# A change to a kernel

A Trainium2 kernel in Tile. Each change is traced through the code before it is run; then its result is given, and at the end why.

## The inputs

From the reference program:

~~~python
D_MODEL = 1024
BATCH = 1
SEQ = 1024
DEPTH = 1
MIX_WIDTH = D_MODEL
CONV_WIDTH = MIX_WIDTH // 2
CONV_GROUPS = 8
CONV_K = 3
RET_WIDTH = MIX_WIDTH - CONV_WIDTH
RET_HEADS = 4
RET_HEAD_DIM = RET_WIDTH // RET_HEADS
RET_CHUNK = 128
ROPE_BASE = 10000.0
D_FF = 4 * D_MODEL
NORM_EPS = 1e-6
IN_COLS = 3 * CONV_WIDTH + 4 * RET_WIDTH
kernel_name = "hymba_conv_retention_hybrid"
_drawn_inputs = setup_inputs
def setup_inputs(seed: int = 0) -> dict:
    key = jax.random.key(seed)
    ks = jax.random.split(key, 11)
    f32 = jnp.float32
    x = jax.random.normal(ks[0], (BATCH, SEQ, D_MODEL), f32)
    norm1_g = 1.0 + 0.05 * jax.random.normal(ks[1], (D_MODEL,), f32)
    w_in = jax.random.normal(ks[2], (D_MODEL, IN_COLS), f32) * D_MODEL ** -0.5
    conv_w = jax.random.normal(ks[3], (CONV_K, CONV_WIDTH), f32) * CONV_K ** -0.5
    conv_norm_g = 1.0 + 0.05 * jax.random.normal(ks[4], (CONV_WIDTH,), f32)
    ret_norm_g = 1.0 + 0.05 * jax.random.normal(ks[5], (RET_WIDTH,), f32)
    w_out = jax.random.normal(ks[6], (MIX_WIDTH, D_MODEL), f32) * MIX_WIDTH ** -0.5
    norm2_g = 1.0 + 0.05 * jax.random.normal(ks[7], (D_MODEL,), f32)
    w_up = jax.random.normal(ks[8], (D_MODEL, D_FF), f32) * D_MODEL ** -0.5
    w_down = jax.random.normal(ks[9], (D_FF, D_MODEL), f32) * D_FF ** -0.5
    final_norm_g = 1.0 + 0.05 * jax.random.normal(ks[10], (D_MODEL,), f32)
    return {"x": x, "norm1_g": norm1_g, "w_in": w_in, "conv_w": conv_w,
            "conv_norm_g": conv_norm_g, "ret_norm_g": ret_norm_g, "w_out": w_out,
            "norm2_g": norm2_g, "w_up": w_up, "w_down": w_down,
            "final_norm_g": final_norm_g}
def setup_inputs(seed=0):
    import zlib
    import numpy as np
    out = dict(_drawn_inputs(seed))
    spreads = {}
    factors = {'ret_norm_g': 3.195, 'conv_norm_g': 2.812}
    for name, (base, spread) in spreads.items():
        noise = np.random.default_rng([zlib.crc32(name.encode()), seed]).standard_normal(out[name].shape)
        drawn = base * np.exp(spread * noise) if base else spread * noise
        out[name] = __import__('jax').numpy.asarray(drawn.astype(out[name].dtype))
    for name, factor in factors.items():
        out[name] = (out[name] * factor).astype(out[name].dtype)
    return out
~~~

## The kernel

This version passes the check below.

~~~python
from contextlib import ExitStack
import numpy as np
import concourse.bass as bass
import concourse.tile as tile
from concourse import mybir
from concourse.masks import make_identity
from concourse._compat import with_exitstack
F32 = mybir.dt.float32
F32R = mybir.dt.float32r
AF = mybir.ActivationFunctionType
ALU = mybir.AluOpType
PSUM = bass.MemoryType.PSUM
P = 128
D = 1024
T = 1024
H = 512
KT = D // P
FF = 4096
NH = 4
NC_ = T // P
NBLK = FF // D
EPS = 1e-6
G1, G2, GF, CW, CG, RG = 0, 8, 16, 24, 36, 40
NSMALL = 44
IN_ORDER = [12, 13, 16, 17, 14, 15, 18, 19] + list(range(12)) + [20, 21, 22, 23]
@with_exitstack
def hybrid_layer(
    ctx: ExitStack,
    tc: tile.TileContext,
    xT: bass.AP,
    w_in: bass.AP,
    w_v: bass.AP,
    w_out: bass.AP,
    w_up: bass.AP,
    w_down: bass.AP,
    small: bass.AP,
    rope: bass.AP,
    decay: bass.AP,
    zeta: bass.AP,
    outT: bass.AP,
):
    nc = tc.nc
    act, dve, pool = nc.scalar, nc.vector, nc.gpsimd
    gammas = [1.0 - 2.0 ** (-5.0 - h) for h in range(NH)]
    cp = ctx.enter_context(tc.tile_pool(name="cp", bufs=1))
    big = ctx.enter_context(tc.tile_pool(name="big", bufs=40))
    wp = ctx.enter_context(tc.tile_pool(name="wp", bufs=2))
    tp = ctx.enter_context(tc.tile_pool(name="tp", bufs=5))
    pm = ctx.enter_context(tc.tile_pool(name="pm", bufs=4, space=PSUM))
    pr = ctx.enter_context(tc.tile_pool(name="pr", bufs=4, space=PSUM))
    mixer = ctx.enter_context(ExitStack())
    xp = mixer.enter_context(tc.tile_pool(name="xp", bufs=1))
    ctx.enter_context(tc.manual_schedule())
    n_ = [0]
    def nm(s):
        n_[0] += 1
        return f"{s}{n_[0]}"
    def unit(dt=F32, s="u"):
        return big.tile([P, T], dt, tag="u", name=nm(s))
    def tmp():
        return tp.tile([P, H], F32, tag="t", name=nm("t"))
    def whole(tag):
        return cp.tile([P, T], F32, tag=tag, name=nm(tag))
    def bank(pool_=None):
        return (pool_ or pm).tile([P, H], F32, tag="b", name=nm("b"))
    def f32(ap):
        return ap.bitcast(F32)
    hs = [slice(0, H), slice(H, T)]
    sm = cp.tile([P, NSMALL], F32, name="sm")
    nc.sync.dma_start(sm, small)
    xt = [unit(s="xt") for _ in range(KT)]
    wv = [unit(s="wv") for _ in range(KT // 2)]
    for k in range(KT):
        nc.sync.dma_start(xt[k][:, hs[0]], xT[k * P : (k + 1) * P, hs[0]])
        nc.sync.dma_start(wv[k // 2][:, hs[k % 2]], w_v[k * P : (k + 1) * P, :])
    for k in range(KT):
        nc.sync.dma_start(xt[k][:, hs[1]], xT[k * P : (k + 1) * P, hs[1]])
    stream = [w_in[f] for f in IN_ORDER] + [w_out[i] for i in range(KT)]
    for b in range(NBLK):
        stream += [w_up[b * KT + f] for f in range(KT)]
        stream += [w_down[b, i] for i in range(KT)]
    raws, parts = [], []
    def fetch_w():
        if stream:
            raw = wp.tile([P, KT, P], F32, tag="wr", name=nm("wr"))
            nc.sync.dma_start(raw, stream.pop(0))
            raws.append(raw)
    def split_w(raw, hi, lo):
        for c in (slice(0, 4), slice(4, 8)):
            act.copy(hi[:, c, :], raw[:, c, :])
            dve.tensor_sub(lo[:, c, :], raw[:, c, :], f32(hi[:, c, :]))
    def prepare_w():
        if raws:
            if len(stream) + len(raws) < KT - 1:
                hi = unit(F32R, "wdh").rearrange("p (a b) -> p a b", b=P)
                lo = unit(F32R, "wdl").rearrange("p (a b) -> p a b", b=P)
            else:
                hi = wp.tile([P, KT, P], F32R, tag="wh", name=nm("wh"))
                lo = wp.tile([P, KT, P], F32R, tag="wl", name=nm("wl"))
            split_w(raws.pop(0), hi, lo)
            parts.append((hi, lo))
            fetch_w()
    fetch_w()
    fetch_w()
    ones = cp.tile([P, P], F32, name="ones")
    dve.memset(ones, 1.0)
    onesr = cp.tile([P, P], F32R, name="onesr")
    dve.tensor_copy(onesr, ones)
    eps = cp.tile([P, 1], F32, name="eps")
    dve.memset(eps, EPS)
    blk = xp.tile([P, P], F32, name="blk")
    dve.memset(blk, 0.0)
    dve.memset(blk[0:64, 0:64], 1.0)
    dve.memset(blk[64:128, 64:128], 1.0)
    blkr = xp.tile([P, P], F32R, name="blkr")
    dve.tensor_copy(blkr, blk)
    ident = xp.tile([P, P], F32, name="ident")
    make_identity(nc, ident)
    def split_scaled(src, g, sl, hi, lo):
        act.activation(hi[:, sl], src[:, sl], AF.Copy, scale=g)
        dve.scalar_tensor_tensor(
            lo[:, sl], src[:, sl], g, f32(hi[:, sl]), ALU.mult, ALU.subtract
        )
    def add_square(ssq, src, sl, first):
        if first:
            act.square(ssq[:, sl], src[:, sl])
        else:
            t = tmp()
            n = sl.stop - sl.start
            act.square(t[:, :n], src[:, sl])
            pool.tensor_add(ssq[:, sl], ssq[:, sl], t[:, :n])
    uh = [unit(F32R, "uh") for _ in range(KT)]
    ul = [unit(F32R, "ul") for _ in range(KT)]
    vh = [unit(F32R, "vh") for _ in range(KT // 2)]
    vl = [unit(F32R, "vl") for _ in range(KT // 2)]
    ssq = whole("ssq")
    R = whole("R")
    for half, sl in enumerate(hs):
        for k in range(KT):
            split_scaled(xt[k], sm[:, G1 + k : G1 + k + 1], sl, uh[k], ul[k])
            if half == 0:
                vs = hs[k % 2]
                act.copy(vh[k // 2][:, vs], wv[k // 2][:, vs])
                dve.tensor_sub(vl[k // 2][:, vs], wv[k // 2][:, vs], f32(vh[k // 2][:, vs]))
            add_square(ssq, xt[k], sl, k == 0)
    prepare_w()
    dec = xp.tile([P, NH, P], F32, name="dec")
    nc.sync.dma_start(dec, decay)
    zxt = xp.tile([P, NH], F32, name="zxt")
    nc.sync.dma_start(zxt, zeta)
    ropes = [unit(s="rope") for _ in range(6)]
    for i, t in enumerate(ropes):
        nc.sync.dma_start(t, rope[i])
    def rnorm_tokens(ssq_, sl, R, pool_=pr):
        n = sl.stop - sl.start
        b = bank(pool_)
        nc.tensor.matmul(b[:, :n], ones, ssq_[:, sl], start=True, stop=True)
        t = tmp()
        act.activation(t[:, :n], b[:, :n], AF.Sqrt, bias=eps, scale=1.0 / D)
        dve.reciprocal(R[:, sl], t[:, :n])
    v = [unit(s="v") for _ in range(NC_ // 2)]
    rtok = cp.tile([P, NC_], F32, name="rtok")
    zr = xp.tile([P, NH, NC_], F32, name="zr")
    for half in range(2):
        vb = [bank(pr if half else pm) for _ in range(4)]
        for k in range(KT):
            vs = hs[k % 2]
            for a, b in ((uh, vh), (uh, vl), (ul, vh)):
                for i in range(4):
                    tsl = slice((half * 4 + i) * P, (half * 4 + i + 1) * P)
                    nc.tensor.matmul(
                        vb[i],
                        a[k][:, tsl],
                        b[k // 2][:, vs],
                        start=(k == 0 and a is uh and b is vh),
                        stop=(k == KT - 1 and a is ul),
                    )
            if half == 1 and k == 3:
                for sl in hs:
                    rnorm_tokens(ssq, sl, R, pm)
                for i in (0, 1, 4, 5, 2, 3):
                    pool.tensor_mul(ropes[i], ropes[i], R)
                for c, sl in ((0, hs[0]), (4, hs[1])):
                    t = tmp().rearrange("p (a b) -> p a b", b=P)
                    dve.tensor_mul(
                        t,
                        R[:, sl].rearrange("p (a b) -> p a b", b=P),
                        ident[:, None, :].to_broadcast([P, 4, P]),
                    )
                    dve.reduce_sum(rtok[:, c : c + 4], t, axis=mybir.AxisListType.X)
                for h in range(NH):
                    dve.tensor_scalar_mul(zr[:, h, :], rtok, zxt[:, h : h + 1])
        for i in range(4):
            c = half * 4 + i
            act.copy(v[c // 2][:, hs[c % 2]], vb[i])
    prepare_w()
    def project(w, rh, rl, segs=hs, korder=range(KT), mid={}):
        hi, lo = w
        out = [bank() for _ in segs]
        ks = list(korder)
        for n, k in enumerate(ks):
            if n in mid:
                mid[n]()
            for j, (a, r) in enumerate(((hi, rh), (hi, rl), (lo, rh))):
                for b, sl in zip(out, segs):
                    nc.tensor.matmul(
                        b[:, : sl.stop - sl.start],
                        a[:, k, :],
                        r[k][:, sl],
                        start=(n == 0 and j == 0),
                        stop=(n == len(ks) - 1 and j == 2),
                    )
        return out
    y_h = [None] * KT
    y_l = [None] * KT
    asked, begun, ending, y_ends = [], [], [], []
    def begin():
        while asked and 2 * len(begun) + len(ending) < 4:
            y, w, inv_n, done = asked.pop(0)
            sq = tmp()
            sh, slo = (xp.tile([P, H], F32R, tag="s", name=nm("s"), bufs=4) for _ in range(2))
            act.square(sq, y)
            act.copy(sh, sq)
            dve.tensor_sub(slo, sq, f32(sh))
            begun.append((w, sh, slo, inv_n, done))
    def sums():
        for w, sh, slo, inv_n, done in begun:
            b = bank(pr)
            nc.tensor.matmul(b, w, sh, start=True, stop=False)
            nc.tensor.matmul(b, w, slo, start=False, stop=True)
            rt = xp.tile([P, H], F32, tag="s", name=nm("r"), bufs=4)
            act.activation(rt, b, AF.Sqrt, bias=eps, scale=inv_n)
            ending.append((rt, done))
        begun.clear()
    def end():
        for rt, done in ending:
            dve.reciprocal(rt, rt)
        for rt, done in ending:
            done(rt)
        end_y()
        ending.clear()
    def put_y(idx, sl, yn):
        act.copy(y_h[idx][:, sl], yn)
        y_ends.append((y_l[idx][:, sl], yn, y_h[idx][:, sl]))
    def end_y():
        for lo, yn, hi in y_ends:
            dve.tensor_sub(lo, yn, f32(hi))
        y_ends.clear()
    def new_y(idx):
        if y_h[idx] is None:
            y_h[idx], y_l[idx] = unit(F32R, "yh"), unit(F32R, "yl")
    steps = []
    def step():
        while steps:
            try:
                next(steps[0])
                break
            except StopIteration:
                steps.pop(0)
    def tile_in(evac, more=False):
        z = project(parts.pop(0), uh, ul, mid={4: step, 7: sums} if more else {7: sums})
        prepare_w()
        evac(z)
        step()
        begin()
        end()
    def rot_tiles(ct, st):
        ac, as_ = unit(s="ac"), unit(s="as")
        def evac_a(A):
            for half, sl in enumerate(hs):
                dve.tensor_mul(ac[:, sl], A[half], ct[:, sl])
                dve.tensor_mul(as_[:, sl], A[half], st[:, sl])
        tile_in(evac_a, True)
        q = [unit(s="q") for _ in range(2)]
        def evac(B):
            for half, sl in enumerate(hs):
                t2, t3 = tmp(), tmp()
                dve.tensor_mul(t2, B[half], st[:, sl])
                dve.tensor_mul(t3, B[half], ct[:, sl])
                lo_, up_ = slice(0, 64), slice(64, 128)
                pool.tensor_sub(q[0][lo_, sl], ac[lo_, sl], t2[lo_])
                dve.tensor_sub(q[1][lo_, sl], ac[up_, sl], t2[up_])
                dve.tensor_add(q[0][up_, sl], t3[lo_], as_[lo_, sl])
                pool.tensor_add(q[1][up_, sl], t3[up_], as_[up_, sl])
        tile_in(evac, True)
        return q
    o_n = {}
    def gate_tile(h):
        g = unit(s="g")
        def evac(z):
            new_y(4 + h)
            t = [tmp(), tmp()]
            for half, sl in enumerate(hs):
                dve.tensor_mul(t[half], z[half], R[:, sl])
                act.activation(g[:, sl], t[half], AF.Silu)
            for half, sl in enumerate(hs):
                dve.scalar_tensor_tensor(
                    t[half], g[:, sl], sm[:, RG + h : RG + h + 1], o_n[h][:, sl],
                    ALU.mult, ALU.mult,
                )
                put_y(4 + h, sl, t[half])
            end_y()
        tile_in(evac)
    def retention(p, q, k):
        h0 = 2 * p
        S = None
        pend = None
        o = [unit(s="o") for _ in range(2)]
        for c in range(NC_ + 1):
            new = None
            if c < NC_:
                sl = slice(c * P, (c + 1) * P)
                bs = bank(pr)
                for j in range(2):
                    nc.tensor.matmul(
                        bs[:, j * P : (j + 1) * P], k[j][:, sl], q[j][:, sl], start=True, stop=True
                    )
                kz = None
                if c < NC_ - 1:
                    bt = bank(pr)
                    for j in range(2):
                        nc.tensor.transpose(bt[:, j * P : (j + 1) * P], k[j][:, sl], ident)
                sc = xp.tile([P, 2 * P], F32, tag="h", name=nm("h"), bufs=4)
                dve.scalar_tensor_tensor(
                    sc, bs[:, : 2 * P], rtok[:, c : c + 1],
                    dec[:, h0 : h0 + 2, :].rearrange("p a b -> p (a b)"), ALU.mult, ALU.mult,
                )
                if c < NC_ - 1:
                    kz = xp.tile([P, 2 * P], F32, tag="h", name=nm("h"), bufs=4)
                    for j in range(2):
                        act.activation(
                            kz[:, j * P : (j + 1) * P],
                            bt[:, j * P : (j + 1) * P],
                            AF.Copy,
                            scale=zr[:, h0 + j, c : c + 1],
                        )
                new = (c, sc, kz)
            if pend is not None:
                pc, sc, kz = pend
                psl = slice(pc * P, (pc + 1) * P)
                vt = v[pc // 2]
                v0 = (pc % 2) * H + h0 * P
                bo = bank(pr)
                for j in range(2):
                    js = slice(j * P, (j + 1) * P)
                    vj = vt[:, v0 + j * P : v0 + (j + 1) * P]
                    nc.tensor.matmul(bo[:, js], vj, sc[:, js], start=True, stop=(S is None))
                    if S is not None:
                        nc.tensor.matmul(bo[:, js], S[:, js], q[j][:, psl], start=False, stop=True)
                if kz is not None:
                    bk = bank(pr)
                    for j in range(2):
                        js = slice(j * P, (j + 1) * P)
                        vj = vt[:, v0 + j * P : v0 + (j + 1) * P]
                        nc.tensor.matmul(bk[:, js], kz[:, js], vj, start=True, stop=True)
                for j in range(2):
                    act.copy(o[j][:, psl], bo[:, j * P : (j + 1) * P])
                if kz is not None:
                    Sn = xp.tile([P, 2 * P], F32, tag="S", name=nm("S"), bufs=2)
                    if S is None:
                        dve.tensor_copy(Sn, bk[:, : 2 * P])
                    else:
                        for j in range(2):
                            js = slice(j * P, (j + 1) * P)
                            dve.scalar_tensor_tensor(
                                Sn[:, js], S[:, js], gammas[h0 + j] ** P, bk[:, js], ALU.mult, ALU.add
                            )
                    S = Sn
                if pc % 4 == 3:
                    half = pc // 4
                    for j in range(2):
                        def done(rt, j=j, half=half):
                            pool.tensor_mul(o[j][:, hs[half]], o[j][:, hs[half]], rt)
                            o_n[h0 + j] = o[j]
                        asked.append((o[j][:, hs[half]], onesr, 1.0 / P, done))
            pend = new
            yield
    def conv_tiles(i):
        a, cv = unit(s="a"), unit(s="cv")
        w = [sm[:, CW + 3 * i + j : CW + 3 * i + j + 1] for j in range(3)]
        def evac_c(z):
            for half, sl in enumerate(hs):
                dve.tensor_mul(a[:, sl], z[half], R[:, sl])
        def evac_h(z):
            for half, sl in enumerate(hs):
                t = tmp()
                dve.tensor_mul(t, z[half], R[:, sl])
                pool.tensor_mul(a[:, sl], a[:, sl], t)
            for sl in hs:
                act.activation(cv[:, sl], a[:, sl], AF.Copy, scale=w[2])
                for j in (1, 2):
                    to = slice(max(sl.start, j), sl.stop)
                    dve.scalar_tensor_tensor(
                        cv[:, to], a[:, to.start - j : to.stop - j], w[2 - j], cv[:, to],
                        ALU.mult, ALU.add,
                    )
        def evac_b(z):
            new_y(i)
            for half, sl in enumerate(hs):
                t = tmp()
                dve.tensor_mul(t, z[half], R[:, sl])
                pool.tensor_mul(a[:, sl], t, cv[:, sl])
                def done(rt, sl=sl):
                    yn = tmp()
                    dve.scalar_tensor_tensor(
                        yn, a[:, sl], sm[:, CG + i : CG + i + 1], rt, ALU.mult, ALU.mult
                    )
                    put_y(i, sl, yn)
                asked.append((a[:, sl], blkr, 1.0 / 64, done))
        for evac in (evac_c, evac_h, evac_b):
            tile_in(evac)
    q0 = rot_tiles(ropes[0], ropes[1])
    k0 = rot_tiles(ropes[4], ropes[5])
    steps.append(retention(0, q0, k0))
    q1 = rot_tiles(ropes[2], ropes[3])
    k1 = rot_tiles(ropes[4], ropes[5])
    steps.append(retention(1, q1, k1))
    for i in range(4):
        conv_tiles(i)
    for h in range(NH):
        gate_tile(h)
    assert not (steps and next(steps[0], 1) is None) and not asked and not begun
    x2 = [unit(s="x2") for _ in range(KT)]
    for i in range(KT):
        nc.sync.dma_start(x2[i], xT[i * P : (i + 1) * P, :])
    u2h = [unit(F32R, "u2h") for _ in range(KT)]
    u2l = [unit(F32R, "u2l") for _ in range(KT)]
    ssq2 = whole("ssq")
    for i in range(KT):
        z = project(parts.pop(0), y_h, y_l)
        for half, sl in enumerate(hs):
            dve.tensor_add(x2[i][:, sl], x2[i][:, sl], z[half])
            split_scaled(x2[i], sm[:, G2 + i : G2 + i + 1], sl, u2h[i], u2l[i])
            add_square(ssq2, x2[i], sl, i == 0)
        prepare_w()
    R2 = whole("R")
    mixer.close()
    def second_norm():
        for sl in hs:
            rnorm_tokens(ssq2, sl, R2)
    for b in range(NBLK):
        hh, hl = [], []
        for f in range(KT):
            z = project(parts.pop(0), u2h, u2l, mid={6: second_norm} if b == 0 and f == 0 else {})
            prepare_w()
            th, tl = unit(F32R, "hh"), unit(F32R, "hl")
            for half, sl in enumerate(hs):
                a = tmp()
                act.activation(a, z[half], AF.Relu)
                pool.tensor_mul(a, a, R2[:, sl])
                s = tmp()
                act.square(s, a)
                dve.tensor_copy(th[:, sl], s)
                dve.tensor_sub(tl[:, sl], s, f32(th[:, sl]))
            hh.append(th)
            hl.append(tl)
        if b < NBLK - 1:
            for i in range(KT):
                z = project(parts.pop(0), hh, hl)
                for half, sl in enumerate(hs):
                    dve.tensor_add(x2[i][:, sl], x2[i][:, sl], z[half])
                prepare_w()
    wd = []
    R3, ssq3 = whole("R"), whole("ssq")
    def finish(sl):
        rnorm_tokens(ssq3, sl, R3)
        for i in range(KT):
            dve.scalar_tensor_tensor(
                x2[i][:, sl], x2[i][:, sl], sm[:, GF + i : GF + i + 1], R3[:, sl],
                ALU.mult, ALU.mult,
            )
            nc.sync.dma_start(outT[i * P : (i + 1) * P, sl], x2[i][:, sl])
    last = None
    for sl in (slice(0, 512), slice(512, 768), slice(768, 1024)):
        n = sl.stop - sl.start
        for i in range(KT):
            if len(wd) == i:
                wd.append(parts.pop(0))
            z = project(wd[i], hh, hl, segs=[sl])[0]
            dve.tensor_add(x2[i][:, sl], x2[i][:, sl], z[:, :n])
            add_square(ssq3, x2[i], sl, i == 0)
            prepare_w()
            if i == 1 and last:
                finish(last)
        last = sl
    finish(last)
def _constants():
    half = P // 2
    inv = np.float32(1) / (10000.0 ** (np.arange(half) / half)).astype(np.float32)
    ang = (np.arange(T, dtype=np.float32)[None, :] * inv[:, None]).astype(np.float64)
    cos, sin = (np.tile(f(ang), (2, 1)) for f in (np.cos, np.sin))
    lg = np.log(1.0 - 2.0 ** (-5.0 - np.arange(NH)))
    i = np.arange(P)
    xi = np.exp(lg[:, None] * (np.arange(T) % P + 1.0)[None])
    xi = [np.repeat(xi[2 * p : 2 * p + 2], half, axis=0) for p in range(2)]
    rope = np.stack([cos * xi[0], sin * xi[0], cos * xi[1], sin * xi[1], cos, sin])
    scale = P**-0.5
    decay = np.where(
        (i[None, :] >= i[:, None])[:, None, :],
        np.exp(lg[None, :] * (-1.0 - i)[:, None])[:, :, None] * scale,
        0.0,
    )
    zeta = np.exp(lg[None, :] * (P - 1.0 - i)[:, None]) * scale
    return [np.ascontiguousarray(a, np.float32) for a in (rope, decay, zeta)]
def kernel(x, norm1_g, w_in, conv_w, conv_norm_g, ret_norm_g, w_out, norm2_g, w_up, w_down,
           final_norm_g):
    import concourse.bacc as bacc
    from concourse.bass_utils import run_bass_kernel_spmd
    def arr(a):
        return np.asarray(a)
    def cols(a, n):
        return arr(a).reshape(n, P).T
    def tiles(w, order):
        w = arr(w)
        return np.stack([w[:, o].reshape(-1, P, P).transpose(1, 0, 2) for o in order])
    wi = arr(w_in)
    r = np.arange(P)
    order = []
    for i in range(4):
        order += [H + i * P + r, 2 * H + i * P + r, i * P + r]
    half = np.arange(64)
    for base in (3 * H, 4 * H):
        for p in range(2):
            for part in range(2):
                order.append(
                    np.concatenate([base + (2 * p + j) * P + part * 64 + half for j in range(2)])
                )
    for i in range(4):
        order.append(6 * H + i * P + r)
    full = [i * P + r for i in range(KT)]
    wd = arr(w_down)
    small = np.concatenate(
        [
            cols(norm1_g, 8),
            cols(norm2_g, 8),
            cols(final_norm_g, 8),
            arr(conv_w).reshape(3, 4, P).transpose(2, 1, 0).reshape(P, 12),
            cols(conv_norm_g, 4),
            cols(ret_norm_g, 4),
        ],
        axis=1,
    )
    rope, decay, zeta = _constants()
    arrays = {
        "xT": arr(x)[0].T,
        "w_in_t": tiles(wi, order),
        "w_v": wi[:, 5 * H : 6 * H],
        "w_out_t": tiles(w_out, full),
        "w_up_t": tiles(w_up, [i * P + r for i in range(FF // P)]),
        "w_down_t": np.stack([tiles(wd[b * D : (b + 1) * D], full) for b in range(FF // D)]),
        "small": small,
        "rope": rope,
        "decay": decay,
        "zeta": zeta,
    }
    arrays = {k: np.ascontiguousarray(a) for k, a in arrays.items()}
    nc = bacc.Bacc(
        "TRN2", target_bir_lowering=False, num_devices=1, dynamic_dma_scratch_size=1024
    )
    args = [
        nc.dram_tensor(k, a.shape, mybir.dt.from_np(a.dtype), kind="ExternalInput").ap()
        for k, a in arrays.items()
    ]
    args.append(nc.dram_tensor("outT", (D, T), F32, kind="ExternalOutput").ap())
    with tile.TileContext(nc) as tc:
        hybrid_layer(tc, *args)
    res = run_bass_kernel_spmd(nc, [arrays], core_ids=[0])
    return np.ascontiguousarray(res.results[0]["outT"].T)[None]
~~~

## The check

Each version is built for the chip and then run in the instruction-level simulator with its race detector on. The run must end, and the outputs must be finite and agree with the reference within bounds. A version can fail by a data race, a semaphore race, a deadlock, NaN or inf, wrong values, a read of memory that it has not written, or a refusal by the build. The simulator fills memory that was never written with NaN and refuses most reads of bytes that still belong to an earlier tile. Tile gives a tile its slot at its first write; tiles of one tag take their slots in the order in which the code first writes them, while other ready work may be reordered; a deadlock over slots is found when the kernel is built.

## Change 1, to the kernel above

~~~diff
--- before.py
+++ after.py
@@ -18,8 +18,11 @@
 FF = 4096
 NH = 4
 NC_ = T // P
-NBLK = FF // D
+HB = 512
+NBLK = FF // HB
+NP_ = FF // (2 * P)
 EPS = 1e-6
+BLOCKS = ("11", "12", "21", "22")
 G1, G2, GF, CW, CG, RG = 0, 8, 16, 24, 36, 40
 NSMALL = 44
 IN_ORDER = [12, 13, 16, 17, 14, 15, 18, 19] + list(range(12)) + [20, 21, 22, 23]
@@ -44,7 +47,8 @@
     gammas = [1.0 - 2.0 ** (-5.0 - h) for h in range(NH)]
     cp = ctx.enter_context(tc.tile_pool(name="cp", bufs=1))
     big = ctx.enter_context(tc.tile_pool(name="big", bufs=40))
-    wp = ctx.enter_context(tc.tile_pool(name="wp", bufs=2))
+    rw = ctx.enter_context(tc.tile_pool(name="rw", bufs=4))
+    wp = ctx.enter_context(tc.tile_pool(name="wp", bufs=4))
     tp = ctx.enter_context(tc.tile_pool(name="tp", bufs=5))
     pm = ctx.enter_context(tc.tile_pool(name="pm", bufs=4, space=PSUM))
     pr = ctx.enter_context(tc.tile_pool(name="pr", bufs=4, space=PSUM))
@@ -59,8 +63,6 @@
         return big.tile([P, T], dt, tag="u", name=nm(s))
     def tmp():
         return tp.tile([P, H], F32, tag="t", name=nm("t"))
-    def whole(tag):
-        return cp.tile([P, T], F32, tag=tag, name=nm(tag))
     def bank(pool_=None):
         return (pool_ or pm).tile([P, H], F32, tag="b", name=nm("b"))
     def f32(ap):
@@ -75,36 +77,52 @@
         nc.sync.dma_start(wv[k // 2][:, hs[k % 2]], w_v[k * P : (k + 1) * P, :])
     for k in range(KT):
         nc.sync.dma_start(xt[k][:, hs[1]], xT[k * P : (k + 1) * P, hs[1]])
-    stream = [w_in[f] for f in IN_ORDER] + [w_out[i] for i in range(KT)]
-    for b in range(NBLK):
-        stream += [w_up[b * KT + f] for f in range(KT)]
-        stream += [w_down[b, i] for i in range(KT)]
-    raws, parts = [], []
-    def fetch_w():
-        if stream:
-            raw = wp.tile([P, KT, P], F32, tag="wr", name=nm("wr"))
-            nc.sync.dma_start(raw, stream.pop(0))
+    feed = []
+    for f in IN_ORDER:
+        feed += [(w_in[f, c], rw) for c in range(2)]
+    for half in range(2):
+        for i in range(KT):
+            feed += [(w_out[i, c], rw) for c in range(2)]
+    raws, plan, parts = [], [], []
+    def fetch():
+        if feed:
+            src, pool_ = feed.pop(0)
+            raw = pool_.tile([P, 4, P], F32, tag="r", name=nm("r"))
+            nc.sync.dma_start(raw, src)
             raws.append(raw)
-    def split_w(raw, hi, lo):
-        for c in (slice(0, 4), slice(4, 8)):
-            act.copy(hi[:, c, :], raw[:, c, :])
-            dve.tensor_sub(lo[:, c, :], raw[:, c, :], f32(hi[:, c, :]))
-    def prepare_w():
-        if raws:
-            if len(stream) + len(raws) < KT - 1:
-                hi = unit(F32R, "wdh").rearrange("p (a b) -> p a b", b=P)
-                lo = unit(F32R, "wdl").rearrange("p (a b) -> p a b", b=P)
-            else:
-                hi = wp.tile([P, KT, P], F32R, tag="wh", name=nm("wh"))
-                lo = wp.tile([P, KT, P], F32R, tag="wl", name=nm("wl"))
-            split_w(raws.pop(0), hi, lo)
-            parts.append((hi, lo))
-            fetch_w()
-    fetch_w()
-    fetch_w()
+    def take():
+        raw = raws.pop(0)
+        fetch()
+        return raw
+    def split_piece(raw):
+        hi = wp.tile([P, 4, P], F32R, tag="wh", name=nm("wh"))
+        lo = wp.tile([P, 4, P], F32R, tag="wl", name=nm("wl"))
+        act.copy(hi, raw)
+        dve.tensor_sub(lo, raw, f32(hi))
+        return hi, lo
+    staged = []
+    def stage(n=1):
+        for _ in range(n):
+            if plan:
+                src, split = plan.pop(0)
+                staged.append((src(), split))
+    def prepare(n=1):
+        for _ in range(n):
+            if not staged:
+                stage()
+            if staged:
+                src, split = staged.pop(0)
+                parts.append(split(src))
+                if deep:
+                    stage()
+    plain = (take, split_piece)
+    deep = []
+    plan += [plain] * len(feed)
+    for _ in range(3):
+        fetch()
     ones = cp.tile([P, P], F32, name="ones")
     dve.memset(ones, 1.0)
-    onesr = cp.tile([P, P], F32R, name="onesr")
+    onesr = xp.tile([P, P], F32R, name="onesr")
     dve.tensor_copy(onesr, ones)
     eps = cp.tile([P, 1], F32, name="eps")
     dve.memset(eps, EPS)
@@ -133,8 +151,8 @@
     ul = [unit(F32R, "ul") for _ in range(KT)]
     vh = [unit(F32R, "vh") for _ in range(KT // 2)]
     vl = [unit(F32R, "vl") for _ in range(KT // 2)]
-    ssq = whole("ssq")
-    R = whole("R")
+    ssq = xp.tile([P, T], F32, name="ssq")
+    R = xp.tile([P, T], F32, name="R")
     for half, sl in enumerate(hs):
         for k in range(KT):
             split_scaled(xt[k], sm[:, G1 + k : G1 + k + 1], sl, uh[k], ul[k])
@@ -143,7 +161,7 @@
                 act.copy(vh[k // 2][:, vs], wv[k // 2][:, vs])
                 dve.tensor_sub(vl[k // 2][:, vs], wv[k // 2][:, vs], f32(vh[k // 2][:, vs]))
             add_square(ssq, xt[k], sl, k == 0)
-    prepare_w()
+    prepare(2)
     dec = xp.tile([P, NH, P], F32, name="dec")
     nc.sync.dma_start(dec, decay)
     zxt = xp.tile([P, NH], F32, name="zxt")
@@ -193,23 +211,29 @@
         for i in range(4):
             c = half * 4 + i
             act.copy(v[c // 2][:, hs[c % 2]], vb[i])
-    prepare_w()
-    def project(w, rh, rl, segs=hs, korder=range(KT), mid={}):
-        hi, lo = w
-        out = [bank() for _ in segs]
-        ks = list(korder)
-        for n, k in enumerate(ks):
-            if n in mid:
-                mid[n]()
-            for j, (a, r) in enumerate(((hi, rh), (hi, rl), (lo, rh))):
-                for b, sl in zip(out, segs):
-                    nc.tensor.matmul(
-                        b[:, : sl.stop - sl.start],
-                        a[:, k, :],
-                        r[k][:, sl],
-                        start=(n == 0 and j == 0),
-                        stop=(n == len(ks) - 1 and j == 2),
-                    )
+    prepare(2)
+    def mm(piece, banks, rhs, start, stop, ks=range(4)):
+        hi, lo = piece
+        ops = [(a, r, k) for k in ks for a, r in ((hi, 0), (hi, 1), (lo, 0))]
+        for i, (a, r, k) in enumerate(ops):
+            for n, b in enumerate(banks):
+                nc.tensor.matmul(
+                    b, a[:, k, :], rhs(n, k)[r],
+                    start=(start and i == 0), stop=(stop and i == len(ops) - 1),
+                )
+    def project(rh, rl, half=(), mid=()):
+        out = [bank() for _ in hs]
+        for c in range(2):
+            mm(
+                parts.pop(0), out,
+                lambda n, k: (rh[4 * c + k][:, hs[n]], rl[4 * c + k][:, hs[n]]),
+                c == 0, c == 1,
+            )
+            if c == 0:
+                for f in half:
+                    f()
+        for f in mid:
+            f()
         return out
     y_h = [None] * KT
     y_l = [None] * KT
@@ -258,8 +282,8 @@
             except StopIteration:
                 steps.pop(0)
     def tile_in(evac, more=False):
-        z = project(parts.pop(0), uh, ul, mid={4: step, 7: sums} if more else {7: sums})
-        prepare_w()
+        z = project(uh, ul, [step] if more else [], [sums])
+        prepare(2)
         evac(z)
         step()
         begin()
@@ -423,67 +447,342 @@
     x2 = [unit(s="x2") for _ in range(KT)]
     for i in range(KT):
         nc.sync.dma_start(x2[i], xT[i * P : (i + 1) * P, :])
-    u2h = [unit(F32R, "u2h") for _ in range(KT)]
-    u2l = [unit(F32R, "u2l") for _ in range(KT)]
-    ssq2 = whole("ssq")
-    for i in range(KT):
-        z = project(parts.pop(0), y_h, y_l)
-        for half, sl in enumerate(hs):
-            dve.tensor_add(x2[i][:, sl], x2[i][:, sl], z[half])
-            split_scaled(x2[i], sm[:, G2 + i : G2 + i + 1], sl, u2h[i], u2l[i])
-            add_square(ssq2, x2[i], sl, i == 0)
-        prepare_w()
-    R2 = whole("R")
+    un = [None] * KT
     mixer.close()
-    def second_norm():
-        for sl in hs:
-            rnorm_tokens(ssq2, sl, R2)
+    hp = ctx.enter_context(tc.tile_pool(name="hp", bufs=4))
+    rv = ctx.enter_context(tc.tile_pool(name="rv", bufs=3))
+    st = ctx.enter_context(tc.tile_pool(name="st", bufs=2))
+    def square_into(ssq, src, first):
+        n = src.shape[-1]
+        if first:
+            act.square(ssq[:, :n], src)
+        else:
+            t = tmp()
+            act.square(t[:, :n], src)
+            pool.tensor_add(ssq[:, :n], ssq[:, :n], t[:, :n])
+    def rnorm(sums_, r):
+        n = r.shape[-1]
+        b = bank(pr)
+        for i, q in enumerate(sums_):
+            nc.tensor.matmul(b[:, :n], ones, q, start=(i == 0), stop=(i == len(sums_) - 1))
+        t = tmp()
+        act.activation(t[:, :n], b[:, :n], AF.Sqrt, bias=eps, scale=1.0 / D)
+        dve.reciprocal(r, t[:, :n])
+    U = {}
+    def put_hi(name, j, src):
+        u = unit(F32R, "U")
+        act.copy(u[:, :H], src)
+        U.setdefault(name, [None] * 4)[j] = (u[:, :H], u[:, H:])
+    def put_lo(name, j, src, eng=dve):
+        hi, lo = U[name][j]
+        eng.tensor_sub(lo, src, f32(hi))
+    def put_block(name, j, src):
+        put_hi(name, j, src)
+        put_lo(name, j, src)
+    r_half = [None, None]
+    def norm_half(half, ssq):
+        r_half[half] = ssq[:, :H]
+        rnorm([ssq[:, :H], ssq[:, H:]], r_half[half])
+    def normed(k, half, eng):
+        eng.tensor_mul(un[k][:, hs[half]], un[k][:, hs[half]], r_half[half])
+    def out_tile(i, half, ssq):
+        sl = hs[half]
+        b = bank()
+        for c in range(2):
+            mm(
+                parts.pop(0), [b],
+                lambda n, k: (y_h[4 * c + k][:, sl], y_l[4 * c + k][:, sl]),
+                c == 0, c == 1,
+            )
+        prepare(2)
+        dve.tensor_add(x2[i][:, sl], x2[i][:, sl], b)
+        if i < KT - 1:
+            square_into(ssq[:, :H], x2[i][:, sl], i == 0)
+        else:
+            act.square(ssq[:, H:], x2[i][:, sl])
+        if un[i] is None:
+            un[i] = unit(s="un")
+        act.activation(un[i][:, sl], x2[i][:, sl], AF.Copy, scale=sm[:, G2 + i : G2 + i + 1])
+    EARLY = 2
+    order0, order1 = (5, 6, 7, 4, 3), (1, 2, 5, 6, 7, 4, 3)
+    def pair_plan(p, order):
+        s_ = {}
+        def get(name):
+            if name not in s_:
+                s_[name] = take()
+            return s_[name]
+        def s1():
+            if "s1" not in s_:
+                a21, a22 = get("21"), get("22")
+                s_["s1"] = st.tile([P, 4, P], F32, tag="s", name=nm("s"))
+                pool.tensor_add(s_["s1"], a21, a22)
+            return s_["s1"]
+        def s2():
+            if "s2" not in s_:
+                s_["s2"] = s1()
+                pool.tensor_sub(s_["s2"], s_["s2"], get("11"))
+            return s_["s2"]
+        def s3():
+            pool.tensor_sub(get("21"), get("11"), get("21"))
+            return get("21")
+        def s4():
+            pool.tensor_sub(get("12"), get("12"), s2())
+            return get("12")
+        src = {
+            1: lambda: get("11"), 2: lambda: get("12"), 3: s4, 4: lambda: get("22"),
+            5: s1, 6: s2, 7: s3,
+        }
+        return [(src[n], split_piece) for n in order]
+    def feed_pair(p, names):
+        for n in names:
+            feed.append((w_up[p, BLOCKS.index(n)], rv if n in ("11", "12") else rw))
+    for p in range(EARLY):
+        feed_pair(p, ("11", "12"))
+        plan += [plain, plain]
+    for names in (("21", "22"), ("11",), ("12",)):
+        for p in range(EARLY):
+            feed_pair(p, names)
+    plan += [x for xs in zip(*(pair_plan(p, order0) for p in range(EARLY))) for x in xs]
     for b in range(NBLK):
-        hh, hl = [], []
-        for f in range(KT):
-            z = project(parts.pop(0), u2h, u2l, mid={6: second_norm} if b == 0 and f == 0 else {})
-            prepare_w()
-            th, tl = unit(F32R, "hh"), unit(F32R, "hl")
+        for p in (2 * b, 2 * b + 1):
+            if p >= EARLY:
+                feed_pair(p, ("11", "12", "21", "22"))
+                plan += pair_plan(p, order1)
+        if b < NBLK - 1:
+            feed += [(w_down[b, i], rw) for i in range(KT)]
+            plan += [plain] * KT
+    def last_piece(raw):
+        u = unit(F32R, "wd").rearrange("p (c a b) -> p c a b", a=4, b=P)
+        act.copy(u[:, 0], raw)
+        dve.tensor_sub(u[:, 1], raw, f32(u[:, 0]))
+        return u[:, 0], u[:, 1]
+    feed += [(w_down[NBLK - 1, i], rw) for i in range(KT)]
+    plan += [(take, last_piece)] * KT
+    for half in range(2):
+        ssq2 = hp.tile([P, T], F32, tag="u", name=nm("ssq"))
+        for i in range(KT):
+            if half == 1:
+                if i == 1:
+                    norm_half(0, ssq_first)
+                for j in ((), (0,), (1,), (2,), (3,), (4,), (5, 6), (7,))[i]:
+                    normed(j, 0, dve)
+                    put_block("11" if j < 4 else "21", j % 4, un[j][:, hs[0]])
+            out_tile(i, half, ssq2)
+        ssq_first = ssq2
+    deep.append(1)
+    stage(2)
+    hid = {}
+    def new_hid(p):
+        for m in (2 * p, 2 * p + 1):
+            hid[m] = (hp.tile([P, T], F32R, tag="u", name=nm("hh")), unit(F32R, "hl"))
+    def put_hid(m, half, c, soon=False):
+        hh, hl = hid[m]
+        sl = hs[half]
+        if soon:
+            dve.scalar_tensor_tensor(c, c, 0.0, c, ALU.max, ALU.mult)
+        else:
+            act.activation(c, c, AF.Relu)
+            act.square(c, c)
+        act.copy(hh[:, sl], c)
+        owed.append(lambda: dve.tensor_sub(hl[:, sl], c, f32(hh[:, sl])))
+    owed = []
+    def pay():
+        while owed:
+            owed.pop(0)()
+    def product(n):
+        name = {1: "11", 2: "21", 3: "22", 4: "t4", 5: "t1", 6: "t2", 7: "t3"}[n]
+        b = bank((pm, pr)[n % 2])
+        mm(parts.pop(0), [b], lambda _, k: U[name][k], True, True)
+        pay()
+        return b
+    def add(a, b):
+        t = tmp()
+        dve.tensor_add(t, a, b)
+        return t
+    def first_products(p):
+        b = product(1)
+        p1 = tmp()
+        act.copy(p1, b)
+        prepare()
+        b = product(2)
+        new_hid(p)
+        c = add(p1, b)
+        prepare()
+        put_hid(2 * p, 0, c)
+        return p1
+    class Pair:
+        def __init__(self, p, p1):
+            self.p, self.acc = p, p1
+        def go(self, n):
+            self.take(n, product(n))
+        def take(self, n, b):
+            p, acc = self.p, self.acc
+            ready = None
+            if n == 5:
+                self.b5 = b
+            if n in (6, 7, 4):
+                dve.tensor_add(acc, acc, b)
+            if n == 6:
+                self.u4 = add(acc, self.b5)
+            if n == 7:
+                ready = (2 * p + 1, 1, add(acc, self.b5))
+            if n == 3:
+                dve.tensor_add(self.u4, self.u4, b)
+                ready = (2 * p, 1, self.u4)
+            if n == 4:
+                ready = (2 * p + 1, 0, acc)
+            soon = p % 2 and n in (4, 3)
+            if not soon:
+                prepare()
+            if ready:
+                put_hid(*ready, soon)
+            if soon:
+                prepare()
+    early, sums2 = [], []
+    for p in range(EARLY):
+        b = product(1)
+        p1 = tmp()
+        act.copy(p1, b)
+        early.append(Pair(p, p1))
+        if p == 0:
+            norm_half(1, ssq2)
+            prepare()
+        b = product(2)
+        if p == 0:
+            prepare()
+        sums2.append((p, p1, b))
+    lo_, hi_ = hs
+    def first_sums():
+        for p, p1, b in sums2:
+            new_hid(p)
+            put_hid(2 * p, 0, add(p1, b))
+    def t1():
+        for j in range(4):
+            normed(j, 1, dve)
+            pool.tensor_sub(un[j][:, lo_], un[j][:, hi_], un[j][:, lo_])
+            put_hi("t1", j, un[j][:, lo_])
+        for j in range(4):
+            normed(4 + j, 1, dve)
+            put_lo("t1", j, un[j][:, lo_])
+    def t2():
+        for j in range(4):
+            dve.tensor_sub(un[j][:, lo_], un[4 + j][:, hi_], un[j][:, lo_])
+            put_hi("t2", j, un[j][:, lo_])
+            if j:
+                put_lo("t2", j - 1, un[j - 1][:, lo_])
+        put_lo("t2", 3, un[3][:, lo_])
+    def t3():
+        for j in range(4):
+            pool.tensor_sub(un[j][:, hi_], un[4 + j][:, hi_], un[j][:, hi_])
+            put_block("t3", j, un[j][:, hi_])
+    def t4():
+        for j in range(4):
+            pool.tensor_sub(un[4 + j][:, lo_], un[4 + j][:, lo_], un[j][:, lo_])
+            put_block("t4", j, un[4 + j][:, lo_])
+    def t22():
+        for j in range(4):
+            put_hi("22", j, un[4 + j][:, hi_])
+            put_lo("22", j, un[4 + j][:, hi_], pool)
+    t1()
+    prepare(2)
+    for n, then in ((5, t2), (6, t3), (7, t4), (4, t22), (3, None)):
+        bs = [product(n) for _ in early]
+        if n == 6:
+            first_sums()
+        if then:
+            then()
+        pay()
+        for pair, b in zip(early, bs):
+            pair.take(n, b)
+    for b in range(NBLK):
+        for p in (2 * b, 2 * b + 1):
+            if p >= EARLY:
+                pair = Pair(p, first_products(p))
+                for n in order1[2:]:
+                    pair.go(n)
+        if b == NBLK - 1:
+            break
+        hk = [hid[4 * b + k] for k in range(4)]
+        def rhs(n, k):
+            return hk[k][0][:, hs[n]], hk[k][1][:, hs[n]]
+        for i in range(KT):
+            if i < 2:
+                if i == 0:
+                    ws = [parts.pop(0), parts.pop(0)]
+                    zs = [[bank(q) for _ in hs] for q in (pr, pm)]
+                    for w, z in zip(ws, zs):
+                        mm(w, z, rhs, True, False, (0, 1, 3))
+                    pay()
+                mm(ws[i], zs[i], rhs, False, True, (2,))
+                z = zs[i]
+            else:
+                z = [bank() for _ in hs]
+                mm(parts.pop(0), z, rhs, True, True)
+            prepare()
             for half, sl in enumerate(hs):
-                a = tmp()
-                act.activation(a, z[half], AF.Relu)
-                pool.tensor_mul(a, a, R2[:, sl])
-                s = tmp()
-                act.square(s, a)
-                dve.tensor_copy(th[:, sl], s)
-                dve.tensor_sub(tl[:, sl], s, f32(th[:, sl]))
-            hh.append(th)
-            hl.append(tl)
-        if b < NBLK - 1:
-            for i in range(KT):
-                z = project(parts.pop(0), hh, hl)
-                for half, sl in enumerate(hs):
-                    dve.tensor_add(x2[i][:, sl], x2[i][:, sl], z[half])
-                prepare_w()
+                dve.tensor_add(x2[i][:, sl], x2[i][:, sl], z[half])
+    hk = [hid[4 * b + k] for k in range(4)]
+    pay()
     wd = []
-    R3, ssq3 = whole("R"), whole("ssq")
-    def finish(sl):
-        rnorm_tokens(ssq3, sl, R3)
-        for i in range(KT):
-            dve.scalar_tensor_tensor(
-                x2[i][:, sl], x2[i][:, sl], sm[:, GF + i : GF + i + 1], R3[:, sl],
-                ALU.mult, ALU.mult,
-            )
-            nc.sync.dma_start(outT[i * P : (i + 1) * P, sl], x2[i][:, sl])
+    ssq3, R3 = unit(s="ssq"), unit(s="R3")
+    finishing = []
+    def finish(sl, sums_, out):
+        n = sl.stop - sl.start
+        G = T // n
+        rnorm(sums_, R3[:, sl])
+        r = R3[:, sl][:, None, :]
+        def scale(g, eng):
+            o3 = out[g].rearrange("p (a b) -> p a b", b=n)
+            eng.tensor_mul(o3, o3, r.to_broadcast([P, G, n]))
+            dst = outT[g * G * P : (g + 1) * G * P, sl].rearrange("(a p) b -> p a b", p=P)
+            nc.sync.dma_start(dst, o3)
+        finishing.extend(
+            lambda g=g: scale(g, pool if g == 1 else dve) for g in range(len(out))
+        )
     last = None
     for sl in (slice(0, 512), slice(512, 768), slice(768, 1024)):
         n = sl.stop - sl.start
+        G = T // n
+        out = []
         for i in range(KT):
             if len(wd) == i:
                 wd.append(parts.pop(0))
-            z = project(wd[i], hh, hl, segs=[sl])[0]
-            dve.tensor_add(x2[i][:, sl], x2[i][:, sl], z[:, :n])
-            add_square(ssq3, x2[i], sl, i == 0)
-            prepare_w()
-            if i == 1 and last:
-                finish(last)
-        last = sl
-    finish(last)
+            z = bank((pm, pr)[i % 2])[:, :n]
+            def rhs(_, k):
+                return hk[k][0][:, sl], hk[k][1][:, sl]
+            if n == H and i == 0:
+                mm(wd[0], [z], rhs, True, False, (0, 1))
+                wd.append(parts.pop(0))
+                z1 = bank(pr)
+                mm(wd[1], [z1], rhs, True, False, (0, 1))
+                mm(wd[0], [z], rhs, False, True, (3, 2))
+            elif n == H and i == 1:
+                z = z1
+                mm(wd[1], [z], rhs, False, True, (3, 2))
+            else:
+                mm(wd[i], [z], rhs, True, True)
+            prepare()
+            x = x2[i][:, sl]
+            dve.tensor_add(x, x, z)
+            if i < KT - 1:
+                square_into(ssq3[:, sl], x, i == 0)
+            else:
+                sq = tmp()[:, :n]
+                act.square(sq, x)
+            if i % G == 0:
+                out.append(unit(s="out"))
+            act.activation(
+                out[-1][:, (i % G) * n : (i % G + 1) * n], x, AF.Copy,
+                scale=sm[:, GF + i : GF + i + 1],
+            )
+            if i == 3 and last:
+                finish(*last)
+            elif finishing:
+                finishing.pop(0)()
+        last = (sl, [ssq3[:, sl], sq], out)
+    finish(*last)
+    while finishing:
+        finishing.pop(0)()
 def _constants():
     half = P // 2
     inv = np.float32(1) / (10000.0 ** (np.arange(half) / half)).astype(np.float32)
@@ -510,9 +809,9 @@
         return np.asarray(a)
     def cols(a, n):
         return arr(a).reshape(n, P).T
-    def tiles(w, order):
+    def pieces(w, order):
         w = arr(w)
-        return np.stack([w[:, o].reshape(-1, P, P).transpose(1, 0, 2) for o in order])
+        return np.stack([w[:, o].reshape(-1, 4, P, P).transpose(0, 2, 1, 3) for o in order])
     wi = arr(w_in)
     r = np.arange(P)
     order = []
@@ -543,11 +842,13 @@
     rope, decay, zeta = _constants()
     arrays = {
         "xT": arr(x)[0].T,
-        "w_in_t": tiles(wi, order),
+        "w_in_t": pieces(wi, order),
         "w_v": wi[:, 5 * H : 6 * H],
-        "w_out_t": tiles(w_out, full),
-        "w_up_t": tiles(w_up, [i * P + r for i in range(FF // P)]),
-        "w_down_t": np.stack([tiles(wd[b * D : (b + 1) * D], full) for b in range(FF // D)]),
+        "w_out_t": pieces(w_out, full),
+        "w_up_t": pieces(w_up, [i * P + r for i in range(FF // P)]).reshape(NP_, 4, P, 4, P),
+        "w_down_t": np.stack(
+            [pieces(wd[b * HB : (b + 1) * HB], full)[:, 0] for b in range(NBLK)]
+        ),
         "small": small,
         "rope": rope,
         "decay": decay,
~~~

### Trace

1. The hunks in order.
- Constants: `NBLK` becomes 8 and `NP_` 16.
- Pools: `rw` 4 slots and `wp` 4 slots per tag, with pieces of [128, 4, 128]; `big` stays at 40 and `tp` at 5. `whole` goes.
- The weight stream becomes `feed`, `raws`, `plan`, `staged` and `parts`.
- `onesr`, `ssq` and `R` move to `xp`.
- `project` consumes two pieces.
- The output projection runs per half, into `x2` and a new `un`, after `mixer.close()`. New pools are `hp` 4, `rv` 3 and `st` 2.
- The up projection becomes seven products per pair, over blocks `U` (tag "u"). The down projection and the final norm are rewritten.
- The host cuts the weights into pieces.

2. Space in bytes per partition. Before:
- `big` 163840, `wp` 24576, `tp` 10240.
- `cp` 176+512+512+4+32+8192 = 9428.
- `xp` 18064. Together 226148.

After: `rw` 8192 plus `wp` 16384 is again 24576, `cp` is 724 and `xp` is 26768. The sum is 226148 once more. After the close, `hp` 16384 + `rv` 6144 + `st` 4096 = 26624, under the 26768 released. The totals match the passing kernel, so space closes.

3. Are tiles moved to `xp` read after the close? `R` is read last in `gate_tile`, `onesr` in `sums`, `ssq` in `rnorm_tokens`. All precede `mixer.close()`. The later `rnorm` reads `ones` and `eps`, which stay in `cp`. Closed.

4. Weight order for the early pairs. The feed gives 11, 12 of p0, then of p1 (plain). It goes on with 21, 22 of p0, 21, 22 of p1, then 11, 11, 12, 12. The zipped `order0` asks 5, 5, 6, 6, 7, 7, 4, 4, 3, 3. `s1` takes 21 and 22, `s2` takes 11, `s4` takes 12, in the same order as the feed. The four 21/22 raws fill `rw`. `rv` has three slots, and its fourth tile (12 of p1) waits for 11 of p0, released by `s3`, which needs no 12. Closed.

5. PSUM in the early section. `product(2)` holds two `pm` banks until `first_sums`. `product(5)` holds two `pr` banks (`self.b5`) until n = 7. At n = 6 `pm` has 2+2 = 4, and `first_sums` frees two. At n = 7 `pr` has 2+2 = 4. Both fit. Each bank holds one accumulation group, started by `start=True` on its first matmul, as the Trainium skill's PSUM page asks for an accumulation chain.

6. Does `hp` suffice? The two `ssq2` tiles carry `r_half`. The first is read last during half 1, the second in `t1`. Then hh for m = 0 and 2 arrives at `first_sums`, and for m = 1 and 3 at n = 7. At most four live. Closed.

7. Tag "u", 40 slots, in half 1 of the output projection. Live are `y_h` 8, `y_l` 8, `x2` 8, `un` 8. The loop adds blocks "11" (4) and "21" (4), the eighth at i = 7 before `out_tile(7, 1)`. The total is exactly 40, with no request above it. After that last `out_tile` the sixteen y tiles are released, leaving `x2` 8, `un` 8, U 8 = 24.

8. Tag "u" through the early products, counting at first writes. `new_hid` calls `unit(F32R, "hl")`, but the first write of hl is the deferred `dve.tensor_sub(hl[:, sl], ...)` in `owed`, run by `pay()`.
- `t1()`: 4 units, total 28.
- n = 5, `t2()`: 4, total 32.
- n = 6: `first_sums` queues hl for m = 0 and 2. `t3()` adds 4, total 36. `pay()` writes those two hl, total 38.
- n = 7: `t4()`. For j = 0 the subtraction into `un[4][:, lo_]` is the last reader of `un[0]`, whose upper half ended in `t3`. So `un[0..3]` leave as four t4 tiles come, and the total returns to 38 (peak 39). Then `take(7)` queues hl for m = 1 and 3 through `ready = (2 * p + 1, 1, ...)`.
- n = 4: `bs = [product(n) for _ in early]` runs first, and `product` ends with `pay()`. That writes hl 1 and hl 3, total 40.

9. Only now comes `t22()`. Its first line, `put_hi("22", j, un[4 + j][:, hi_])`, first-writes a new unit at j = 0. Live at that point: `x2` 8, `un[4..7]` 4, U for 11, 21, t1, t2, t3, t4 = 24, hl 4. That is 40, so this is a 41st request. Can any of the forty go?
- `x2` is the residual, read by every down block.
- The six U blocks are read again by `pair.go(n)` and `first_products` for p = 2 to 15.
- The four hl are read by block 0's down product through `rhs`, which waits for the whole pair. The half (2p, 1) of that pair needs `product(3)`, which reads U["22"].
- `un[4]` is read by this very `put_hi` and by the following `put_lo`, which needs the new tile's hi.
- `un[5..7]` are read by later trips.

So every release lies behind the allocation that is waiting.

10. Could reordering rescue it? Writing "22" before hl 1 and hl 3 would give 39 at j = 0, after which `un[4]` goes. But tiles of one tag are first written in code order, and the hl writes precede `t22()` in it. No other ready work releases a "u" slot. The cycle holds on every schedule.

11. Tag "t", 5 slots, at n = 7. Live are acc and `u4` for both pairs, 4. Pair 0's `add(acc, self.b5)` is the fifth and stays until its owed subtraction, which the code places after pair 1's `add`, the sixth. Here the owed subtraction of pair 0 does not depend on the sixth tile, so hoisting it can free a slot. This is a possible stall only if nothing is hoisted, and it points the same way.

12. Remaining places, briefly. In the tail, blocks and hl units end before `ssq3`, `R3` and "out", and `wd` takes 8 units that displace U as products end. No clearer fault shows there. GpSimd operands in the new lines are all SBUF, so the rule that GpSimd cannot reach PSUM is kept.

13. Weighing: step 9 is certain on every order of work and is met while slots are assigned, before any value is computed. Step 11 is weaker and of the same kind. The forecast is a slot deadlock on tag "u" at `t22`, found at the build.

Verdict before the run: it deadlocks (chance of passing: 10 in 100).

### Result

The version deadlocked.

~~~text
DeadlockException: Deadlock detected!
Tile r789_3923 (needed by I-3924, InstDMACopy from kernel.py::91) is waiting for a slot of tag 'r' of pool 'rw' (bufs=4); all of that tag's slots are held by r730_3665, r771_3849, r775_3859, r785_3911.
Tile t786_3917 (needed by I-3918, InstTensorTensor from kernel.py::600) is waiting for a slot of tag 't' of pool 'tp' (bufs=5); all of that tag's slots are held by t721_3633, t732_3681, t768_3843, t772_3853, t782_3905.
If the tiles on a line above must be live at the same time, raise bufs= for their tag or give some of them another tag.
  line 866, in kernel: with tile.TileContext(nc) as tc:
~~~

## Trying a fix

Step 11: under `manual_schedule`, t786's `add` precedes the owed subtraction releasing t782; t721, t732, t768 and t772 hold the rest. r789 follows: r730 awaits its later split. Payment between takes cures it, `t22` must come before hl 1 and hl 3 are both written (step 9), and depth-two staging overwrites s1 before its split.

~~~diff
--- before.py
+++ after.py
@@ -571,5 +571,5 @@
         ssq_first = ssq2
     deep.append(1)
-    stage(2)
+    stage()
     hid = {}
     def new_hid(p):
@@ -686,5 +686,5 @@
     t1()
     prepare(2)
-    for n, then in ((5, t2), (6, t3), (7, t4), (4, t22), (3, None)):
+    for n, then in ((5, t2), (6, t3), (7, t4), (4, None), (3, None)):
         bs = [product(n) for _ in early]
         if n == 6:
@@ -692,6 +692,8 @@
         if then:
             then()
-        pay()
+        if n == 7:
+            t22()
         for pair, b in zip(early, bs):
+            pay()
             pair.take(n, b)
     for b in range(NBLK):
~~~

Tag "t" now peaks at 5, since t782 is paid before t786. Tag "u" holds 38 before `t22`, at most 40 within it, then 38, and the hl of m = 1 and 3 bring 40. Paying pair 0 at n = 3 also writes hl 0 before the down product reads it. Staging one piece lets `split_piece` read s1 before `s2` overwrites it in pairs 2 to 15. Tag "u" has no spare slot, and the unrun tail remains the risk. Chance of passing: 80 in 100.

The patched version passed the check.

The run confirms the patch as a whole. It cures the slot deadlock for the check; the patched version was not run on a chip. No hunk was tested alone, so the `t22` move and one-piece staging rest on the code, not on a run of their own. Given up: one piece of staging lead, pair 1's sum at n = 7 issued ahead of pair 0's owed subtraction, and `t22` behind `product(4)`.

## Why change 1 failed

The rule comes from the code and the message: under `tc.manual_schedule()`, a release written later on the same engine cannot feed an allocation written before it. Two accumulators, two `u4` results and two sums are six tiles against `bufs=5` unless a subtraction is paid between the takes. Before change 1 no accumulator stayed in `tp` across products, and the deferred subtractions of `y_ends` were written in the same `evac` or `end()` call as the temporaries they read.

On a chip. The build stops while the instructions are being ordered, so no program exists and nothing reaches a chip.

The trace in hindsight. The deadlock came, but by a cause other than the one forecast. Step 11 held the real one and counted its six tiles correctly.
- Step 11, false: "hoisting it can free a slot". The owed subtraction was not hoisted.
- Step 13, false: "Step 11 is weaker". The build stopped at n = 7, before `t22()`.

Steps 8 and 9 recount to 40 live on tag `u` and a 41st at `t22`. Step 8, false in one number: "(peak 39)". The subtraction that reads `un[j]` last comes before the `put_hi` that writes the new t4 tile and needs its result, so `t4()` does not pass 38; the later counts stand. The message lists no `u` tile, so no run showed the fault at `t22`. The patched version does not have it: it calls `t22()` before hl 1 and 3 are written, and the count ends at 40.

Steps 2 to 7 recount right. No step followed the staging depth for the later pairs. With `stage(2)`, staging piece 6 subtracted in place in the tile that piece 5 had still to be split from. Nor did a step see that pair 0's hl at n = 3 was owed until after the down product's first matmuls had read it. The patched version closes both by the code; no run showed either.

Step 12, false in one clause: "blocks and hl units end before `ssq3`". The last block's four hl units are read by the tail's `rhs` through all three slices, so they outlive the first write of `ssq3`. With `x2` 8, hl 4, `wd` 8, `ssq3`, `R3` and at most 8 "out" the tail holds at most 30, so no fault follows.

To carry over. When a change holds accumulators for several pairs at once and defers the last read of a temporary, count that tag's live tiles at each take. Treat a release written later on the same engine as unavailable under `tc.manual_schedule()`, and likewise a release on another engine that itself waits for the blocked instruction.
